# A change to a kernel

A Trainium2 kernel in Tile. Each change is traced through the code before it is run; then its result is given, and at the end why.

## The inputs

From the reference program:

~~~python
D_MODEL = 1024
BATCH = 1
SEQ = 512
DEPTH = 2
GRID_W = 64
CTX_LEN = 256
N_MOD = 9
D_FF = 2816
DEEPNORM_ALPHA = (2.0 * DEPTH) ** 0.25
DEEPNORM_BETA = (8.0 * DEPTH) ** -0.25
LN_EPS = 1e-6
GLA_HEADS = 4
GLA_DK = 32
GLA_DV = 64
GLA_GATE_RANK = 16
GLA_GATE_TAU = 16.0
GLA_CHUNK = 64
GLA_W = GLA_HEADS * GLA_DV
SWA_Q_HEADS = 8
SWA_KV_HEADS = 2
SWA_HEAD_DIM = 64
SWA_WINDOW = 128
SWA_BLOCK = 128
SWA_W = SWA_Q_HEADS * SWA_HEAD_DIM
ROPE_BASE = 10000.0
RWKV_HEADS = 4
RWKV_N = 64
RWKV_DECAY_RANK = 64
RWKV_A_RANK = 64
RWKV_GATE_RANK = 128
RWKV_GN_EPS = 64e-5
RWKV_W = RWKV_HEADS * RWKV_N
RWKV_SIZES = (RWKV_W, RWKV_W, RWKV_W, RWKV_DECAY_RANK, RWKV_DECAY_RANK,
              RWKV_A_RANK, RWKV_A_RANK, RWKV_GATE_RANK)
RWKV_IN = 3 * RWKV_W + 2 * RWKV_DECAY_RANK + 2 * RWKV_A_RANK + RWKV_GATE_RANK
D_IN = (2 * GLA_HEADS * GLA_DK + 2 * GLA_W + 2 * GLA_GATE_RANK
        + SWA_W + 2 * SWA_KV_HEADS * SWA_HEAD_DIM + RWKV_IN)
~~~

The reference program's inputs, by name, type and shape:

~~~text
x: float32 [1, 512, 1024]
c: float32 [1, 1024]
ctx: float32 [1, 256, 1024]
c_ctx: float32 [1024]
w_ada: float32 [2, 1024, 9216]
b_ada: float32 [2, 9216]
ffn1_wg: float32 [2, 1024, 2816]
ffn1_wu: float32 [2, 1024, 2816]
ffn1_wd: float32 [2, 2816, 1024]
ffn2_wg: float32 [2, 1024, 2816]
ffn2_wu: float32 [2, 1024, 2816]
ffn2_wd: float32 [2, 2816, 1024]
ln_g: float32 [2, 3, 1024]
ln_b: float32 [2, 3, 1024]
w_in: float32 [2, 1024, 2720]
w_out: float32 [2, 1024, 1024]
gla_gate_up: float32 [2, 2, 16, 128]
gla_gate_bias: float32 [2, 2, 128]
gla_norm_g: float32 [2, 256]
swa_sink: float32 [2, 8]
rwkv_mu: float32 [2, 1152]
rwkv_w0: float32 [2, 2, 256]
rwkv_w_up: float32 [2, 2, 64, 256]
rwkv_a0: float32 [2, 2, 256]
rwkv_a_up: float32 [2, 2, 64, 256]
rwkv_g_up: float32 [2, 128, 256]
rwkv_k_k: float32 [2, 256]
rwkv_k_a: float32 [2, 256]
rwkv_r_k: float32 [2, 4, 64]
rwkv_gn_g: float32 [2, 256]
rwkv_gn_b: float32 [2, 256]
~~~

## The kernel

This version passes the check below. Parts that the changes do not touch are left out, as marked.

~~~python
import math
from contextlib import ExitStack
import numpy as np
import concourse.bass as bass
import concourse.tile as tile
from concourse import mybir
F32 = mybir.dt.float32
F32R = mybir.dt.float32r
U32 = mybir.dt.uint32
AF = mybir.ActivationFunctionType
ALU = mybir.AluOpType
PSUM = bass.MemoryType.PSUM
DRAM = bass.MemoryType.DRAM
P = 128
D = 1024
KT = D // P
NX = 512
NC = 256
NT = NX + NC
DEPTH = 2
DFF = 2816
FT = DFF // P
GROUPS = (0, 4, 8, 12, 16, 19, 22)
GMAX = 5
NMOD = 9
ALPHA = (2.0 * DEPTH) ** 0.25
LN_EPS = 1e-6
GN_EPS = 64e-5
C0 = math.exp(-0.5)
TAU = 16.0
NEG = -1.0e30
V_BADA = 0
V_LNG = 72
V_LNB = 96
V_GB = 120
V_NG = 122
V_MU = 124
V_W0 = 133
V_A0 = 137
V_KK = 141
V_KA = 143
V_RK = 145
V_GG = 147
V_GNB = 149
V_SINK = 151
NV = 159
T_RW = 0
T_GQ = 9
T_GK = 10
T_GV = 11
T_GG = 13
T_GZ = 15
T_SQ = 16
T_SK = 20
T_SV = 21
NIN = 22
class Stream:
    def __init__(self, name, idx, n, side):
        self.name, self.idx, self.n, self.side = name, idx, n, side
        self.nb, self.nch, self.nseg = n // P, n // 32, n // 256
X = Stream("x", 0, NX, "left")
C = Stream("c", 1, NC, "right")
def _consts():
# ... lines 64 to 100 left out
    c["i16"] = np.tile(np.eye(16, dtype=f)[None], (P, 1, 1))
# ... lines 102 to 105 left out
    for lv in range(5):
# ... lines 107 to 137 left out
CONSTS = _consts()
class K:
    def __init__(self, ctx, tc, ins, out):
        self.ctx, self.tc, self.nc, self.ins, self.out = ctx, tc, tc.nc, ins, out
    def pool(self, es, name, side=None, bufs=1):
        return es.enter_context(self.tc.tile_pool(name=name, bufs=bufs, side=side))
    def setup(self):
# ... lines 145 to 147 left out
        self.stp = self.pool(ctx, "stp")
        self.open_psum(1, 2, 1)
        self.dp = ctx.enter_context(tc.tile_pool(name="dp", bufs=1, space=DRAM))
        X.up = self.pool(ctx, "upx")
        self.ces = ExitStack()
        C.up = self.pool(self.ces, "upc", "right")
        cc = self.cp.tile([P, KT, 2], F32, name="cc")
        nc.scalar.dma_start(cc, self.ins["cc"])
        self.sc = self.cp.tile([P, KT, 32], F32, name="sc")
# ... lines 157 to 161 left out
        for l in range(DEPTH):
            v = self.cp.tile([P, NV], F32, name=f"vec{l}")
            nc.scalar.dma_start(v, self.ins["vec"][l])
            self.vec.append(v)
            self.ms.append([self.cp.tile([P, KT, 2], F32, name=f"ms{l}_{i}") for i in range(NMOD)])
            d = self.cp.tile([P, 22], F32, name=f"dv{l}")
# ... lines 168 to 173 left out
        self.eps = self.cp.tile([P, 2], F32, name="eps")
# ... lines 175 to 178 left out
        self.im1 = {s.name: [self.dp.tile([16, 4160], F32, name=f"im1{s.name}{i}") for i in range(2)] for s in (X, C)}
        self.im2 = {s.name: [self.dp.tile([16, 4160], F32, name=f"im2{s.name}{i}") for i in range(2)] for s in (X, C)}
        self.nbatch = 0
        self.spill = {(s.name, l): self.dp.tile([P, KT, s.n], F32, name=f"spill{s.name}{l}")
                      for s in (X, C) for l in range(DEPTH)}
    def load_consts(self, pool, names):
        for n in names:
            t = pool.tile(list(CONSTS[n].shape), F32, name=f"c_{n}")
            self.nc.scalar.dma_start(t, self.ins[f"c_{n}"])
            self.c[n] = t
    def open_psum(self, ln, mm, mi):
        self.pes = ExitStack()
        self.nbank = {"ln": ln, "mm": mm, "mi": mi}
        self.pm = self.psum_pool(self.pes, f"pm{mm}")
    def psum_pool(self, es, name):
        return es.enter_context(self.tc.tile_pool(name=name, bufs=1, space=PSUM))
    def pln(self, name):
        return self.pm.tile([P, 512], F32, name=name, tag="ln", bufs=self.nbank["ln"])
    def pmm(self, name):
        return self.pm.tile([P, 512], F32, name=name, tag="mm", bufs=self.nbank["mm"])
    def weights(self, es, s, raw, n):
        self.wpool["f"] = (self.pool(es, f"wf{s.name}{len(self.wnames)}", s.side), raw, n)
        self.wnames.append(0)
    def dump(self, name, t, n):
        pass
    def mark(self, name):
        pass
    def ada_chunk(self, l, ch):
        nc = self.nc
        ps = self.pln(f"ada{l}_{ch}")
        for qt in range(4):
            w = self.wpool["f"][0].tile([P, 2, 256], F32, name=f"wa{l}_{ch}_{qt}", tag="wada", bufs=3)
# ... lines 211 to 216 left out
        r = self.wpool["f"][0].tile([P, 256], F32, name=f"adr{l}_{ch}", tag="adr", bufs=1)
# ... lines 218 to 226 left out
    def ada_some(self, n):
        self.credit += n
        while self.credit >= 1 and self.pending:
            self.credit -= 1
            self.ada_chunk(*self.pending.pop(0))
    def ada_need(self, l, i):
        while any(x[0] < l or (x[0] == l and x[1] // 4 <= i) for x in self.pending):
            self.ada_chunk(*self.pending.pop(0))
    def load_split(self, ap, k0, n, name, lane):
        nc = self.nc
        wp, nr, nw = self.wpool[lane]
        raw = wp.tile([P, 4, P], F32, name=f"r_{name}", tag="raw", bufs=nr)
        nc.sync.dma_start(raw[:, :n], ap[:, k0:k0 + n])
        hi = wp.tile([P, 4, P], F32R, name=f"h_{name}", tag="whi", bufs=nw)
        lo = wp.tile([P, 4, P], F32R, name=f"l_{name}", tag="wlo", bufs=nw)
        nc.scalar.activation(hi[:, :n], raw[:, :n], AF.Copy)
        self.nsplit += 1
        e = nc.vector if self.nsplit % 2 else nc.gpsimd
        e.tensor_tensor(lo[:, :n], raw[:, :n], hi[:, :n].bitcast(F32), ALU.subtract)
        return hi, lo
    def product(self, ps, ap, mh, ml, n, N, name, lane="f"):
        nc = self.nc
        step = 4 if n % 4 == 0 or n > 6 else (n + 1) // 2 if n > 4 else n
        for k0 in range(0, n, step):
            w = min(step, n - k0)
            hi, lo = self.load_split(ap, k0, w, f"{name}_{k0}", lane)
            for k in range(w):
                for a, (wt, mv) in enumerate(((hi, mh), (hi, ml), (lo, mh))):
                    kk = k0 + k
                    nc.tensor.matmul(ps[:, :N], wt[:, k, :], mv[kk][:, :N],
                                     start=kk == 0 and a == 0, stop=kk == n - 1 and a == 2)
    def split(self, hi, lo, src):
        self.nc.scalar.activation(hi, src, AF.Copy)
        self.nc.gpsimd.tensor_tensor(lo, src, hi.bitcast(F32), ALU.subtract)
    def new_u(self, s, nm):
        s.uh = [s.up.tile([P, s.n], F32R, name=f"uh{s.name}{k}_{nm}", tag=f"uh{k}") for k in range(KT)]
        s.ul = [s.up.tile([P, s.n], F32R, name=f"ul{s.name}{k}_{nm}", tag=f"ul{k}") for k in range(KT)]
    def mod_vectors(self, s, l, i, ln):
        nc = self.nc
        nm = f"{s.name}{l}_{i}"
        sh, sc = self.ms[l][3 * i][:, :, s.idx], self.ms[l][3 * i + 1][:, :, s.idx]
        A = self.cp.tile([P, KT], F32, name=f"A{nm}", tag="mvA", bufs=3)
        B = self.cp.tile([P, KT], F32, name=f"B{nm}", tag="mvB", bufs=3)
# ... lines 270 to 280 left out
    def gate_vector(self, s, l, i):
        g = self.cp.tile([P, KT], F32, name=f"gt{s.name}{l}_{i}", tag="gt", bufs=3)
        self.nc.vector.tensor_scalar(g, self.ms[l][3 * i + 2][:, :, s.idx], 1.0 if i == 1 else 0.5, None, ALU.mult)
        return g
    def modulate(self, s, j, t, A, B, pool):
        nc = self.nc
        uf = pool.tile([P, s.n], F32, name="uf", tag="uf", bufs=2)
        nc.vector.tensor_scalar(uf, t, A[:, j:j + 1], B[:, j:j + 1], ALU.mult, ALU.add)
        self.split(s.uh[j], s.ul[j], uf)
    def ffn(self, s, l, f, pool, r, between=0, pmm=None):
# ... lines 291 to 296 left out
        H = {}
        def hidden(m):
# ... lines 299 to 303 left out
            sg = pool.tile([P, n], F32, name="sg" + nm, tag="sg", bufs=2)
            nc.scalar.activation(sg, pg[:, :n], AF.Silu)
            nc.vector.tensor_tensor(sg, sg, pu[:, :n], ALU.mult)
            h = pool.tile([P, n], F32R, name="hh" + nm, tag="hh", bufs=GMAX)
            hlo = pool.tile([P, n], F32R, name="hl" + nm, tag="hl", bufs=GMAX)
# ... lines 309 to 325 left out
    def ln_stat(self, s, j, r, pool):
        nc = self.nc
        n = s.n
        if j == 0:
            s.acc1 = pool.tile([P, n], F32, name="acc1", tag="sg", bufs=2)
            s.acc2 = pool.tile([P, n], F32, name="acc2", tag="sg", bufs=2)
            s.shift = pool.tile([P, n], F32, name="shift", tag="shift")
# ... lines 333 to 339 left out
        else:
            sq = pool.tile([P, n], F32, name="sq", tag="uf", bufs=2)
# ... lines 342 to 344 left out
    def ln_apply(self, s, r, pool, emit):
# ... lines 346 to 355 left out
        ms = pool.tile([P, 4, q], F32, name="lnms", tag="uf", bufs=2)
# ... lines 357 to 370 left out
    def ln_next(self, s, l, i, ln, r, pool, rdst=None):
        nc = self.nc
        self.ada_need(l, 3 * i + 1)
        A, B = self.mod_vectors(s, l, i, ln)
        ll, li = ln
        ag = self.cp.tile([P, 2, KT], F32, name=f"ag{s.name}{l}_{i}", tag="ag", bufs=3)
# ... lines 377 to 379 left out
        def emit(j, t):
            self.modulate(s, j, t, A, B, pool)
            nc.scalar.activation(t, t, AF.Identity, scale=ag[:, 0, j:j + 1], bias=ag[:, 1, j:j + 1])
            if rdst is not None:
                nc.sync.dma_start(rdst[:, j, :], t)
        self.ln_apply(s, r, pool, emit)
    def ln_out(self, s, r, pool):
        nc = self.nc
        v = self.vec[DEPTH - 1]
        def emit(j, t):
            nc.scalar.activation(t, t, AF.Identity, scale=v[:, V_LNG + 16 + j:V_LNG + 17 + j],
                                 bias=v[:, V_LNB + 16 + j:V_LNB + 17 + j])
            nc.sync.dma_start(self.out[j * P:(j + 1) * P, :], t)
        self.ln_apply(s, r, pool, emit)
    def pmi(self, name):
        return self.pm.tile([P, 512], F32, name=name, tag="mi", bufs=self.nbank["mi"])
    def inproj(self, s, l, m, bank=None):
        ps = (bank or self.pmi)(f"pi{s.name}{l}_{m}")
        self.product(ps, self.ins["win"][l, m], s.uh, s.ul, KT, s.n, f"i{s.name}{l}_{m}", "m")
        return ps
    def rw_feature(self, s, l, m, pool, dst, bank):
# ... lines 401 to 403 left out
        F = pool.tile([P, n + 2], F32, name=f"rwF{l}_{m}", tag="rwF")
        S = pool.tile([P, n], F32, name=f"rwS{l}_{m}", tag="rwS")
# ... lines 406 to 412 left out
    def rwkv(self, s, l, wy, y, state, psm=None, psi=None):
# ... lines 414 to 416 left out
        nm = f"{s.name}{l}"
        self.mark("rwkv" + nm)
        alone = psm is not None
        with ExitStack() as es:
            fp = self.pool(es, f"rwf{nm}", s.side)
            sp = self.pool(es, f"rws{nm}", s.side)
            if psm is None:
                pp = self.psum_pool(es, f"rwp{nm}")
                psm = lambda name: pp.tile([P, 512], F32, name=name, tag="l", bufs=4)
            self.load_consts(fp, ("rwm", "lvm", "rst64", "i16"))
            wup = fp.tile([P, 256], F32, name="wup")
            aup = fp.tile([P, 256], F32, name="aup")
            gup = fp.tile([P, 256], F32, name="gup")
# ... lines 430 to 432 left out
            T = [{}, {}]
            if l == 0:
                z = sp.tile([P, 520], F32, name="zero", tag="GM")
# ... lines 436 to 438 left out
            def feature(name, m, p=None):
                t = fp.tile([P, n], F32, name=f"{name}_{m}", tag=name, bufs=1 if p is None else 2)
                self.rw_feature(s, l, m, sp, t, psi)
                for q in ((0, 1) if p is None else (p,)):
                    T[q][name] = t
                return t
            class Lane:
                pass
            def lane(p):
                ln = Lane()
                ln.p, ln.T, ln.y, ln.psm = p, T[p], y[p], psm
                ln.w = (wup, aup, gup)
                ln.sp, ln.wy, ln.VU, ln.vts, ln.seen, ln.seenp, ln.state = sp, wy, None, set(), set(), set(), state
                return ln
            def project(p):
                kx = feature("kx", 2 + p, p)
                k = fp.tile([P, n], F32, name=f"kk{p}", tag="kk", bufs=2)
                sq = sp.tile([P, n], F32, name=f"ksq{p}", tag="rwS")
# ... lines 457 to 472 left out
            def others():
                project(1)
                if wy:
                    feature("zg", 8)
                    nc.scalar.activation(T[0]["zg"], T[0]["zg"], AF.Sigmoid)
# ... lines 478 to 480 left out
            for p in range(2):
                ln = lane(p)
                if wy:
                    T[p]["pr"] = fp.tile([P, n], F32, name=f"pr{p}", tag="pr")
# ... lines 485 to 490 left out
                if wy:
                    self.rw_out(s, l, ln)
                    self.dump(f"{s.name}mix{6 + p}_{l}", ln.y, n)
    def rw_values(self, ln, nm, seg, dst):
        nc = self.nc
        pv = ln.psm("tv" + nm)
        for a in range(2):
            t0 = seg * 256 + a * P
            nc.tensor.transpose(pv[:, a * P:(a + 1) * P], ln.T["vv"][:, t0:t0 + P], self.c["ident"])
        for d in dst:
            for c2 in range(2):
                hs = slice(64 * c2, 64 * c2 + 64)
                nc.scalar.activation(ln.VU[hs, d, c2::2].rearrange("p a h t -> p a (h t)"),
                                     pv[hs, :256].rearrange("p (a t) -> p a t", a=2), AF.Copy)
    def rw_inverse16(self, s, ln, GM, Xt, new):
# ... lines 506 to 512 left out
        B = GM[:, :, :, :, 1, :].rearrange("p d h a t -> p (d h a) t")
# ... lines 514 to 516 left out
        N, M = sq16(new("sg", [272], 2)), new("sg", [272], 2)
# ... lines 518 to 521 left out
        Y = new("TY", [512])
        T = Y[:, 272:336]
# ... lines 524 to 526 left out
        AX = mybir.AxisListType.X
# ... lines 528 to 546 left out
        O = sq16(new("sg", [272], 2))
# ... lines 548 to 553 left out
    def rw_batch(self, s, l, ln, segs, end):
        nc, c = self.nc, self.c
        vec, dv = self.vec[l], self.dv[l]
        p, T, sp, wy, y = ln.p, ln.T, ln.sp, ln.wy, ln.y
        wup, aup, _ = ln.w
        nm = f"{s.name}{l}{p}{segs[0]}"
        self.mark("  batch" + nm)
        W = 256
        sl = [slice(g * W, g * W + W) for g in segs]
        pc = slice(p * P, (p + 1) * P)
        H = [slice(0, 64), slice(64, 128)]
        def new(tag, shape, bufs=1):
            return sp.tile([P] + shape, F32, name=f"{tag}{nm}", tag=tag, bufs=bufs)
# ... lines 567 to 575 left out
        VU = [ln.VU[:, i] for i in vi]
        KB = new("KB", [2, 2, 4, 64])
        kt, bt = KB[:, :, :, 0::3, :], KB[:, :, :, 1:3, :]
        KR = new("KR", [2, 12, 64])
        L = new("L", [2, W])
        er = new("er", [2, 4, 65])
        HB = new("HB", [2, 2, 4, 64])
        rst = c["rst64"].rearrange("p c t -> p (c t)")
# ... lines 584 to 595 left out
        DC = []
# ... lines 597 to 601 left out
        nc.scalar.activation(L, L, AF.Exp, scale=C0)
# ... lines 603 to 628 left out
        GM = new("GM", [2, 2, 2, 6, 64])
# ... lines 630 to 655 left out
        R = new("KB", [2, 2, 2, 2, 64])
        pt = ln.psm("kap" + nm)
# ... lines 658 to 668 left out
                nc.tensor.transpose(pt[:, :, ch, :], HB[:, d, ch // 2, i:i + 2].rearrange("p s t -> p (s t)"), c["ident"])
            nc.scalar.activation(GM[:, d, :, :, 4:6, :].rearrange("p h a c t -> p (h a) (c t)"),
                                 pt.rearrange("p h (a c) t -> p (h a) (c t)", c=2), AF.Copy)
        pa = ln.psm("av" + nm).rearrange("p (d a h t) -> p d a h t", d=2, a=2, h=2)
# ... lines 673 to 680 left out
        for lv in range(2):
            ML = new("ML", [512]).rearrange("p (i t) -> p i t", t=64)
            nc.gpsimd.tensor_tensor(ML, GM[:, :, :, :, 1, :].rearrange("p d h a t -> p (d h a) t"),
                                    c["lvm"][:, lv].unsqueeze(1).to_broadcast([P, 8, 64]), ALU.mult)
            TT = new("TY", [512]).rearrange("p (i t) -> p i t", t=64)
# ... lines 686 to 690 left out
            Y = new("TY", [512]).rearrange("p (i t) -> p i t", t=64)
# ... lines 692 to 708 left out
        RP = new("HB", [2, 2, 4, 64])
        PSI = new("L", [2, 4, 64])
# ... lines 711 to 747 left out
        py = None
# ... lines 749 to 752 left out
        for n in range(4):
# ... lines 754 to 767 left out
            if not fin:
                if s is C and end and n == 3:
                    zn = self.stp.tile([P, 2, 64], F32, name=f"Z{nm}{n}", tag=f"Zst{p}")
                else:
                    zn = sp.tile([P, 2, 64], F32, name=f"Z{nm}{n}", tag="Z", bufs=2)
                nc.vector.tensor_tensor(zn, pz[:, n], PSI[:, :, n, :], ALU.add)
                z = zn
        ln.state[p] = z
# ... lines 776 to 780 left out
    def rw_out(self, s, l, ln):
        nc, c = self.nc, self.c
        vec = self.vec[l]
        n, p, T, y, sp = s.n, ln.p, ln.T, ln.y, ln.sp
        sq = sp.tile([P, n], F32, name=f"rosq{l}{p}", tag="rwS")
# ... lines 786 to 801 left out
        pg = ln.psm("rog")
        nc.tensor.matmul(pg[:, :n], ln.w[2][:, p * P:(p + 1) * P], T["zg"], start=True, stop=True)
        nc.vector.tensor_tensor(y, y, pg[:, :n], ALU.mult)
    def gla(self, s, l, wy, o, state, es, psm, side, psi=None):
        nc, c = self.nc, self.c
        vec, dv = self.vec[l], self.dv[l]
        n, nb, nch = s.n, s.nb, s.nch
        nm = f"{s.name}{l}"
        self.mark("gla" + nm)
        if True:
            fp = self.pool(es, f"glf{nm}", side)
            sp = self.pool(es, f"gls{nm}", side)
            full = lambda t, b=1, pool=sp: pool.tile([P, n], F32, name=f"{t}{nm}", tag=t, bufs=b)
            self.load_consts(fp, ("glm", "rst32"))
            rst = c["rst32"].rearrange("p c t -> p (c t)")[:, :n]
            gu = fp.tile([48, 256], F32, name="ggu")
            nc.sync.dma_start(gu, self.ins["ggu"][l])
            ps = self.inproj(s, l, T_GZ, psi)
            z = fp.tile([48, n], F32, name="glz", tag="glz")
# ... lines 821 to 828 left out
            vtok = fp.tile([P, nb, 256], F32, name="glvt")
            for m in range(2):
                ps = self.inproj(s, l, T_GV + m, psi)
                v = full("glQS", 2)
                nc.vector.tensor_copy(v, ps[:, :n])
                pt = psm("glvt").rearrange("p (a t) -> p a t", t=P)
                for tb in range(nb):
                    nc.tensor.transpose(pt[:, tb, :], v[:, tb * P:(tb + 1) * P], c["ident"])
                nc.scalar.activation(vtok[:, :, m * P:(m + 1) * P], pt[:, :nb, :], AF.Copy)
            gate = []
            if wy:
                for m in range(2):
                    ps = self.inproj(s, l, T_GG + m, psi)
                    g = full(f"glg{m}", 1, fp)
                    nc.scalar.activation(g, ps[:, :n], AF.Silu)
                    gate.append(g)
            yield
            lg, cum = [], []
            for d in range(2):
                a, e = full("gla_a"), full("gla_e")
                x = fp.tile([P, n], F32, name=f"glx{d}")
                pg = psm("glz")
                nc.tensor.matmul(pg[:, :n], gu[:, d * P:(d + 1) * P], z, start=True, stop=True)
                nc.scalar.activation(a, pg[:, :n], AF.Abs, bias=vec[:, V_GB + d:V_GB + d + 1])
                nc.scalar.activation(x, pg[:, :n], AF.Relu, scale=-1.0, bias=dv[:, 20 + d:21 + d])
                nc.scalar.activation(a, a, AF.Exp, scale=-1.0)
                nc.scalar.activation(e, a, AF.Ln, bias=1.0)
                nc.vector.tensor_tensor(x, x, e, ALU.add)
                cm = fp.tile([P, n], F32, name=f"glc{d}")
                if d == 0:
                    nc.vector.tensor_tensor_scan(cm, rst, x, 0.0, ALU.mult, ALU.add)
                else:
                    nc.vector.tensor_tensor_scan(cm[:, ::-1], rst, x[:, ::-1], 0.0, ALU.mult, ALU.add)
                lg.append(x)
                cum.append(cm)
            cv = lambda a: a.rearrange("p (c t) -> p c t", t=32)
            qd, Sall = [], []
            for d in range(2):
                cm = cum[d]
                ed = full("gla_e")
                nc.scalar.activation(ed, cm, AF.Exp, scale=-1.0 / TAU)
                if wy:
                    Q = fp.tile([P, n], F32, name=f"glqd{d}")
                    nc.gpsimd.tensor_tensor(Q, q, ed, ALU.mult)
                    qd.append(Q)
                end = 31 if d == 0 else 0
                Dc = sp.tile([P, nch], F32, name=f"glD{d}", tag="glD", bufs=2)
                nc.vector.tensor_copy(Dc, cv(ed)[:, :, end])
                kh = full("gla_a")
                nc.vector.tensor_tensor(cv(kh), cv(cm)[:, :, end:end + 1].to_broadcast([P, nch, 32]), cv(cm), ALU.subtract)
                nc.scalar.activation(kh, kh, AF.Exp, scale=-1.0 / TAU)
                nc.vector.tensor_tensor(kh, kh, k, ALU.mult)
                kt = sp.tile([P, nb, P], F32, name=f"glkt{d}", tag="glkt")
                pt = psm("glkt").rearrange("p (a t) -> p a t", t=P)
                for tb in range(nb):
                    nc.tensor.transpose(pt[:, tb, :], kh[:, tb * P:(tb + 1) * P], c["ident"])
                nc.scalar.activation(kt, pt[:, :nb, :], AF.Copy)
                U = sp.tile([P, nb, 4, 64], F32, name=f"glU{d}", tag="glU")
                for c4 in range(4):
                    pu = psm("glU").rearrange("p (a t) -> p a t", t=64)
                    rs = slice(32 * c4, 32 * c4 + 32)
                    for tb in range(nb):
                        for h in range(4):
                            nc.tensor.matmul(pu[32 * h:32 * h + 32, tb, :], kt[rs, tb, 32 * h:32 * h + 32],
                                             vtok[rs, tb, 64 * h:64 * h + 64], start=True, stop=True)
                    nc.scalar.activation(U[:, :, c4, :], pu[:, 0:nb, :], AF.Copy)
                U = U.rearrange("p a b c -> p (a b) c")
                S = fp.tile([P, nch, 64], F32, name=f"glS{d}")
                order = list(range(nch)) if d == 0 else list(range(nch - 1, -1, -1))
                if s is C:
                    nc.gpsimd.memset(S[:, order[0], :], 0.0)
                else:
                    nc.gpsimd.tensor_copy(S[:, order[0], :], state["S", d])
                for a, b in zip(order, order[1:] + [None]):
                    if b is None:
                        if s is X:
                            break
                        dst = self.stp.tile([P, 64], F32, name=f"glSe{d}_{l}", tag=f"glSe{d}")
                        state["S", d] = dst
                    else:
                        dst = S[:, b, :]
                    nc.vector.scalar_tensor_tensor(dst, S[:, a, :], Dc[:, a:a + 1], U[:, a, :], ALU.mult, ALU.add)
                Sall.append(S)
            if not wy:
                return
            Acc = fp.tile([P, 4, nb, 32], F32, name="glA", tag="glz")
            cf, cb = cum
            def level(K_, Q_, lv):
                for h in range(4):
                    pa = psm("glA")[:, 0:32 * nb].rearrange("p (a t) -> p a t", t=32)
                    hs = slice(32 * h, 32 * h + 32)
                    for tb in range(nb):
                        for c4 in range(4):
                            ts = slice(tb * P + c4 * 32, tb * P + c4 * 32 + 32)
                            nc.tensor.matmul(pa[32 * c4:32 * c4 + 32, tb, :], K_[hs, ts], Q_[hs, ts], start=True, stop=True)
                    m = c["glm"][:, lv].unsqueeze(1).to_broadcast([P, nb, 32])
                    if lv == 0:
                        nc.vector.tensor_tensor(Acc[:, h], pa, m, ALU.mult)
                    else:
                        nc.vector.copy_predicated(Acc[:, h], m.bitcast(U32), pa)
            Q2 = full("glQS", 2)
            nc.gpsimd.tensor_scalar(Q2, q, 2.0, None, ALU.mult)
            level(k, Q2, 0)
            for lv in range(5):
                hb = 1 << lv
                v4 = lambda a: a.rearrange("p (m s t) -> p m s t", s=2, t=hb)
                QS = full("glQS", 2)
                sh = [P, n // (2 * hb), hb]
                if lv == 0:
                    nc.gpsimd.tensor_copy(v4(QS)[:, :, 0, :], v4(lg[1])[:, :, 0, :])
                    nc.gpsimd.tensor_copy(v4(QS)[:, :, 1, :], v4(lg[0])[:, :, 1, :])
                    KS = k
                else:
                    KS = full("glKS", 2)
# ... lines 943 to 949 left out
                    nc.vector.tensor_tensor(KS, KS, k, ALU.mult)
                nc.scalar.activation(QS, QS, AF.Exp, scale=-1.0 / TAU)
                nc.gpsimd.tensor_tensor(QS, QS, q, ALU.mult)
                level(KS, QS, lv + 1)
            for c4 in range(4):
                rs = slice(32 * c4, 32 * c4 + 32)
                po = psm("glPV")[:, 0:64 * nb].rearrange("p (b a t) -> p b a t", b=2, a=nb)
                for p in range(2):
                    for tb in range(nb):
                        for h2 in range(2):
                            h = 2 * p + h2
                            nc.tensor.matmul(po[64 * h2:64 * h2 + 64, p, tb, :], vtok[rs, tb, 64 * h:64 * h + 64],
                                             Acc[rs, h, tb, :], start=True, stop=True)
                for p in range(2):
                    ov = o[p].rearrange("p (a c t) -> p a c t", c=4, t=32)[:, :, c4, :]
                    nc.scalar.activation(ov, po[:, p], AF.Copy)
            for p in range(2):
                po = psm("glSQ").rearrange("p (c t) -> p c t", t=32)
                for ch in range(nch):
                    for d in range(2):
                        for h2 in range(2):
                            hs = slice(32 * (2 * p + h2), 32 * (2 * p + h2) + 32)
                            ts = slice(ch * 32, ch * 32 + 32)
                            nc.tensor.matmul(po[64 * h2:64 * h2 + 64, ch, :], Sall[d][hs, ch, :], qd[d][hs, ts],
                                             start=d == 0, stop=d == 1)
                nc.vector.tensor_tensor(o[p], o[p], po[:, :nch].rearrange("p c t -> p (c t)"), ALU.add)
                sq = full("gla_e")
                nc.scalar.activation(sq, o[p], AF.Square)
                pr = psm("glrms")
# ... lines 979 to 984 left out
    def swa(self, s, l, wy, o, state, es, psm, pss, side, psi=None):
# ... lines 986 to 988 left out
        n, nb = s.n, s.nb
        nm = f"{s.name}{l}"
        self.mark("swa" + nm)
        if True:
# ... lines 993 to 996 left out
            def rope(a):
                ps = psm("rope")
                nc.tensor.matmul(ps, c["prm"], a, start=True, stop=True)
                t = sp.tile([P, NX], F32, name="ropet", tag="ropet", bufs=1)
                nc.vector.tensor_tensor(t, ps, c["sin"], ALU.mult)
                nc.gpsimd.tensor_tensor(a, a, c["cos"], ALU.mult)
                nc.vector.tensor_tensor(a, a, t, ALU.add)
            def stacked(a, m, name):
                t = fp.tile([P, 2, 2, m], F32R, name=name + nm)
                for g in range(2):
                    src = a[64 * g:64 * g + 64, :m]
                    own, other = slice(64 * g, 64 * g + 64), slice(64 - 64 * g, 128 - 64 * g)
                    for hs in (own, other):
                        nc.scalar.activation(t[hs, g, 0], src, AF.Copy)
                    nc.vector.tensor_tensor(t[own, g, 1], src, t[own, g, 0].bitcast(F32), ALU.subtract)
                    nc.gpsimd.tensor_tensor(t[other, g, 1], src, t[own, g, 0].bitcast(F32), ALU.subtract)
                return t
            kv = self.stp if s is C else fp
            ps = self.inproj(s, l, T_SK, psi)
            k = kv.tile([P, n], F32, name=f"swk{nm}", tag="swk" + s.name)
# ... lines 1017 to 1020 left out
            v = sp.tile([P, n], F32, name="swv", tag="swv", bufs=1)
            nc.scalar.activation(v, ps[:, :n], AF.Copy)
            vtok = kv.tile([P, nb, P], F32, name=f"swvt{nm}", tag="swvt" + s.name)
            pt = psm("swvt").rearrange("p (a t) -> p a t", t=P)
            for tb in range(nb):
                nc.tensor.transpose(pt[:, tb, :], v[:, tb * P:(tb + 1) * P], c["ident"])
# ... lines 1027 to 1032 left out
            KC = stacked(state["k"], NC, "swKC")
            KX = stacked(k, n, "swKX") if s is X else None
            sink8 = fp.tile([P, 8], F32, name="swsk" + nm)
            nc.vector.tensor_scalar(sink8, vec[:, V_SINK:V_SINK + 8], 1.0 / sc, None, ALU.mult)
            def queries(j):
                ps = self.inproj(s, l, T_SQ + j, psi)
                q = sp.tile([P, n], F32, name=f"swq{j}", tag="swq", bufs=1)
# ... lines 1040 to 1042 left out
                QS = sp.tile([P, 2, n], F32R, name=f"swQS{j}", tag="swQS", bufs=2)
# ... lines 1044 to 1050 left out
            for j in range(4):
                QS, nxt = nxt, queries(j + 1) if j < 3 else None
                for qb in range(nb):
# ... lines 1054 to 1057 left out
                    PT = sp.tile([P, 2, 5, P], F32, name="swPT", tag="swPT")
                    for g in range(2):
                        h = j + 4 * g
                        qs = QS[:, g, qb * P:(qb + 1) * P]
                        st = sp.tile([P, 4], F32, name="swst", tag="swst", bufs=4)
                        e = sp.tile([P, 642], F32, name="swSs", tag="swSs")
                        S = pss("swS")
# ... lines 1065 to 1088 left out
                                nc.tensor.transpose(pt[:, i, :], e[:, (b0 + i) * P:(b0 + i + 1) * P], c["ident"])
# ... lines 1090 to 1099 left out
    def mix(self, s, l, alone, state):
        wy = s is X or l < DEPTH - 1
        nm = f"{s.name}{l}"
        with ExitStack() as es:
            mo = [None] * KT
            def outs(name, js):
                if not wy:
                    return
                mp = self.pool(es, f"{name}{nm}", s.side)
                for j in js:
                    mo[j] = mp.tile([P, s.n], F32, name=f"mo{j}_{nm}")
            def bank(pool, tag, bufs, w=512):
                return lambda name: pool.tile([P, w], F32, name=name, tag=tag, bufs=bufs)
            if alone:
                outs("mo", range(KT))
                pp = self.psum_pool(es, "xp" + nm)
                pr, pt = bank(pp, "l", 2), bank(pp, "t", 2)
                side = "right" if s.side == "left" else "left"
                rw = self.rwkv(s, l, wy, mo[6:8], state, pr, pt)
                next(rw)
                with ExitStack() as e2:
                    pg = bank(self.psum_pool(e2, "xg" + nm), "g", 4)
                    gl = self.gla(s, l, wy, mo[0:2], state, e2, pg, side, pt)
                    next(rw)
                    next(gl)
# ... lines 1125 to 1133 left out
            else:
# ... lines 1135 to 1139 left out
                with ExitStack() as e2:
                    pp = self.psum_pool(e2, "glp" + nm)
                    for _ in self.gla(s, l, wy, mo[0:2], state, e2, bank(pp, "g", 4), s.side):
                        pass
                with ExitStack() as e2:
                    pp = self.psum_pool(e2, "swp" + nm)
                    self.swa(s, l, wy, mo[2:6], state, e2, bank(pp, "t", 2), bank(pp, "s", 1, 1024), s.side)
            self.mark("mixs" + nm)
            if wy:
# ... lines 1149 to 1165 left out
    def first(self, s, between):
        nc = self.nc
        with ExitStack() as es:
            rp = self.pool(es, f"r{s.name}0", s.side)
            pool = self.pool(es, f"f{s.name}0", s.side)
            r = [rp.tile([P, s.n], F32, name=f"r{s.name}0_{j}") for j in range(KT)]
            self.weights(es, s, 8 if s is C else 4, 3 if s is C else 2)
            self.ada_need(0, 1)
            A, B = self.mod_vectors(s, 0, 0, None)
# ... lines 1175 to 1179 left out
            with ExitStack() as e2:
                pmm = None
                if s is C:
                    pp = self.psum_pool(e2, "mmc")
                    pmm = lambda name: pp.tile([P, 512], F32, name=name, tag="mmc", bufs=2)
                self.ffn(s, 0, 0, pool, r, between, pmm)
            self.ln_next(s, 0, 1, (0, 0), r, pool, self.spill[s.name, 0])
    def rest(self, s, l, between):
        with ExitStack() as es:
            rp = self.pool(es, f"r{s.name}{l + 1}", s.side)
            pool = self.pool(es, f"f{s.name}{l + 1}", s.side)
            r = [rp.tile([P, s.n], F32, name=f"r{s.name}{l + 1}_{j}") for j in range(KT)]
# ... lines 1192 to 1205 left out
        state = [{} for _ in range(DEPTH)]
# ... lines 1207 to 1227 left out
    def cols(w):
        L, kk, mm = w.shape
        return w.reshape(L, kk // P, P, mm // P, P).transpose(0, 3, 2, 1, 4)
# ... lines 1231 to 1260 left out
    def put(c0, x):
        n = x.shape[1] // P
        v[:, :, c0:c0 + n] = x.reshape(DEPTH, n, P).transpose(0, 2, 1)
# ... lines 1264 to 1281 left out
def build(tc, ins, out):
    with ExitStack() as ctx:
        K(ctx, tc, ins, out).run()
def kernel(**inputs):
# ... lines 1286 to 1289 left out
    for name, a in layout(inputs).items():
        arrays[f"in_{name}"] = a
        ins[name] = nc.dram_tensor(f"in_{name}", a.shape, mybir.dt.from_np(a.dtype), kind="ExternalInput").ap()
    out = nc.dram_tensor("out_0", (D, NX), F32, kind="ExternalOutput").ap()
# ... lines 1294 to 1298 left out
~~~

## The check

Each version is built for the chip and then run in the instruction-level simulator with its race detector on. The run must end, and the outputs must be finite and agree with the reference within bounds. A version can fail by a data race, a semaphore race, a deadlock, NaN or inf, wrong values, a read of memory that it has not written, or a refusal by the build. The simulator fills memory that was never written with NaN and refuses most reads of bytes that still belong to an earlier tile. Tile gives a tile its slot at its first write; tiles of one tag take their slots in the order in which the code first writes them, while other ready work may be reordered; a deadlock over slots is found when the kernel is built. The race detector takes semaphore waits and drains, with what follows from them, as order. Queue order serves between TensorE's matmuls and transposes, except in the row-tile case below; on another engine it does not order a compute instruction's write after an earlier compute instruction's read, whatever the distance. It also counts as data races, when nothing orders them, two engines on one PSUM bank and 32-partition quadrant, reads included; two matmuls from different row tiles of one tiling mode into one bank and quadrant; and two Pool instructions in which different Q7 cores both read or both write the same 16 partitions, the cores being counted from each operand's start partition. A wait on an engine's compute instruction covers its earlier compute instructions. Most reads of SBUF or PSUM bytes last written under another tensor's name are refused, padding included.

## Change 1, to the kernel above

~~~diff
--- before.py
+++ after.py
@@ -813,7 +813,6 @@
             sp = self.pool(es, f"gls{nm}", side)
             full = lambda t, b=1, pool=sp: pool.tile([P, n], F32, name=f"{t}{nm}", tag=t, bufs=b)
             self.load_consts(fp, ("glm", "rst32"))
-            rst = c["rst32"].rearrange("p c t -> p (c t)")[:, :n]
             gu = fp.tile([48, 256], F32, name="ggu")
             nc.sync.dma_start(gu, self.ins["ggu"][l])
             ps = self.inproj(s, l, T_GZ, psi)
@@ -843,9 +842,10 @@
                     nc.scalar.activation(g, ps[:, :n], AF.Silu)
                     gate.append(g)
             yield
+            cv = lambda a: a.rearrange("p (c t) -> p c t", t=32)
             lg, cum = [], []
             for d in range(2):
-                a, e = full("gla_a"), full("gla_e")
+                a, e = full("glKS", 2), full("gla_e")
                 x = fp.tile([P, n], F32, name=f"glx{d}")
                 pg = psm("glz")
                 nc.tensor.matmul(pg[:, :n], gu[:, d * P:(d + 1) * P], z, start=True, stop=True)
@@ -855,14 +855,14 @@
                 nc.scalar.activation(e, a, AF.Ln, bias=1.0)
                 nc.vector.tensor_tensor(x, x, e, ALU.add)
                 cm = fp.tile([P, n], F32, name=f"glc{d}")
+                rst = c["rst32"].rearrange("p c t -> p (c t)")[:, :n]
                 if d == 0:
                     nc.vector.tensor_tensor_scan(cm, rst, x, 0.0, ALU.mult, ALU.add)
                 else:
                     nc.vector.tensor_tensor_scan(cm[:, ::-1], rst, x[:, ::-1], 0.0, ALU.mult, ALU.add)
                 lg.append(x)
                 cum.append(cm)
-            cv = lambda a: a.rearrange("p (c t) -> p c t", t=32)
-            qd, Sall = [], []
+            kh, qd, D = [], [], []
             for d in range(2):
                 cm = cum[d]
                 ed = full("gla_e")
@@ -872,60 +872,79 @@
                     nc.gpsimd.tensor_tensor(Q, q, ed, ALU.mult)
                     qd.append(Q)
                 end = 31 if d == 0 else 0
-                Dc = sp.tile([P, nch], F32, name=f"glD{d}", tag="glD", bufs=2)
+                Dc = sp.tile([P, nch], F32, name=f"glD{d}")
                 nc.vector.tensor_copy(Dc, cv(ed)[:, :, end])
-                kh = full("gla_a")
-                nc.vector.tensor_tensor(cv(kh), cv(cm)[:, :, end:end + 1].to_broadcast([P, nch, 32]), cv(cm), ALU.subtract)
-                nc.scalar.activation(kh, kh, AF.Exp, scale=-1.0 / TAU)
-                nc.vector.tensor_tensor(kh, kh, k, ALU.mult)
-                kt = sp.tile([P, nb, P], F32, name=f"glkt{d}", tag="glkt")
-                pt = psm("glkt").rearrange("p (a t) -> p a t", t=P)
-                for tb in range(nb):
-                    nc.tensor.transpose(pt[:, tb, :], kh[:, tb * P:(tb + 1) * P], c["ident"])
-                nc.scalar.activation(kt, pt[:, :nb, :], AF.Copy)
-                U = sp.tile([P, nb, 4, 64], F32, name=f"glU{d}", tag="glU")
-                for c4 in range(4):
-                    pu = psm("glU").rearrange("p (a t) -> p a t", t=64)
-                    rs = slice(32 * c4, 32 * c4 + 32)
+                D.append(Dc)
+                h = fp.tile([P, n], F32, name=f"glkh{d}")
+                nc.vector.tensor_tensor(cv(h), cv(cm)[:, :, end:end + 1].to_broadcast([P, nch, 32]), cv(cm), ALU.subtract)
+                nc.scalar.activation(h, h, AF.Exp, scale=-1.0 / TAU)
+                nc.vector.tensor_tensor(h, h, k, ALU.mult)
+                kh.append(h)
+            def double(w):
+                for d in range(2):
+                    Dv = D[d].rearrange("p (m s) -> p m s", s=2)
+                    kv = kh[d].rearrange("p (m s t) -> p m s t", s=2, t=w)
+                    bc = [P, n // (2 * w), w]
+                    nc.vector.tensor_tensor(kv[:, :, d], kv[:, :, d], Dv[:, :, 1 - d:2 - d].to_broadcast(bc), ALU.mult)
+                    if wy:
+                        qv = qd[d].rearrange("p (m s t) -> p m s t", s=2, t=w)
+                        nc.gpsimd.tensor_tensor(qv[:, :, 1 - d], qv[:, :, 1 - d], Dv[:, :, d:d + 1].to_broadcast(bc), ALU.mult)
+                    D2 = sp.tile([P, n // (2 * w)], F32, name=f"glD{d}_{w}")
+                    nc.vector.tensor_tensor(D2, Dv[:, :, 0], Dv[:, :, 1], ALU.mult)
+                    D[d] = D2
+            def states():
+                Sall = []
+                for d in range(2):
+                    kt = sp.tile([P, nb, P], F32, name=f"glkt{d}", tag="glkt")
+                    pt = psm("glkt").rearrange("p (a t) -> p a t", t=P)
+                    for tb in range(nb):
+                        nc.tensor.transpose(pt[:, tb, :], kh[d][:, tb * P:(tb + 1) * P], c["ident"])
+                    nc.scalar.activation(kt, pt[:, :nb, :], AF.Copy)
+                    U = psm("glU").rearrange("p (a t) -> p a t", t=64)
                     for tb in range(nb):
                         for h in range(4):
-                            nc.tensor.matmul(pu[32 * h:32 * h + 32, tb, :], kt[rs, tb, 32 * h:32 * h + 32],
-                                             vtok[rs, tb, 64 * h:64 * h + 64], start=True, stop=True)
-                    nc.scalar.activation(U[:, :, c4, :], pu[:, 0:nb, :], AF.Copy)
-                U = U.rearrange("p a b c -> p (a b) c")
-                S = fp.tile([P, nch, 64], F32, name=f"glS{d}")
-                order = list(range(nch)) if d == 0 else list(range(nch - 1, -1, -1))
-                if s is C:
-                    nc.gpsimd.memset(S[:, order[0], :], 0.0)
-                else:
-                    nc.gpsimd.tensor_copy(S[:, order[0], :], state["S", d])
-                for a, b in zip(order, order[1:] + [None]):
-                    if b is None:
-                        if s is X:
-                            break
-                        dst = self.stp.tile([P, 64], F32, name=f"glSe{d}_{l}", tag=f"glSe{d}")
-                        state["S", d] = dst
+                            nc.tensor.matmul(U[32 * h:32 * h + 32, tb, :], kt[:, tb, 32 * h:32 * h + 32],
+                                             vtok[:, tb, 64 * h:64 * h + 64], start=True, stop=True)
+                    S = fp.tile([P, nb, 64], F32, name=f"glS{d}")
+                    order = list(range(nb)) if d == 0 else list(range(nb - 1, -1, -1))
+                    if s is C:
+                        nc.gpsimd.memset(S[:, order[0], :], 0.0)
                     else:
-                        dst = S[:, b, :]
-                    nc.vector.scalar_tensor_tensor(dst, S[:, a, :], Dc[:, a:a + 1], U[:, a, :], ALU.mult, ALU.add)
-                Sall.append(S)
+                        nc.gpsimd.tensor_copy(S[:, order[0], :], state["S", d])
+                    for a, b in zip(order, order[1:] + [None]):
+                        if b is None:
+                            if s is X:
+                                break
+                            dst = self.stp.tile([P, 64], F32, name=f"glSe{d}_{l}", tag=f"glSe{d}")
+                            state["S", d] = dst
+                        else:
+                            dst = S[:, b, :]
+                        nc.vector.scalar_tensor_tensor(dst, S[:, a, :], D[d][:, a:a + 1], U[:, a, :], ALU.mult, ALU.add)
+                    Sall.append(S)
+                return Sall
             if not wy:
+                double(32)
+                double(64)
+                states()
                 return
-            Acc = fp.tile([P, 4, nb, 32], F32, name="glA", tag="glz")
+            G = 4 * nb
+            Acc = fp.tile([P, G, 32], F32, name="glA", tag="glz")
+            A = fp.tile([P, G, P], F32, name="glB")
             cf, cb = cum
             def level(K_, Q_, lv):
+                pa = psm("glA")[:, 0:32 * G].rearrange("p (a t) -> p a t", t=32)
                 for h in range(4):
-                    pa = psm("glA")[:, 0:32 * nb].rearrange("p (a t) -> p a t", t=32)
                     hs = slice(32 * h, 32 * h + 32)
                     for tb in range(nb):
                         for c4 in range(4):
                             ts = slice(tb * P + c4 * 32, tb * P + c4 * 32 + 32)
-                            nc.tensor.matmul(pa[32 * c4:32 * c4 + 32, tb, :], K_[hs, ts], Q_[hs, ts], start=True, stop=True)
-                    m = c["glm"][:, lv].unsqueeze(1).to_broadcast([P, nb, 32])
-                    if lv == 0:
-                        nc.vector.tensor_tensor(Acc[:, h], pa, m, ALU.mult)
-                    else:
-                        nc.vector.copy_predicated(Acc[:, h], m.bitcast(U32), pa)
+                            nc.tensor.matmul(pa[32 * c4:32 * c4 + 32, h * nb + tb, :], K_[hs, ts], Q_[hs, ts],
+                                             start=True, stop=True)
+                m = c["glm"][:, lv].unsqueeze(1).to_broadcast([P, G, 32])
+                if lv == 0:
+                    nc.vector.tensor_tensor(Acc, pa, m, ALU.mult)
+                else:
+                    nc.vector.copy_predicated(Acc, m.bitcast(U32), pa)
             Q2 = full("glQS", 2)
             nc.gpsimd.tensor_scalar(Q2, q, 2.0, None, ALU.mult)
             level(k, Q2, 0)
@@ -953,26 +972,55 @@
                 level(KS, QS, lv + 1)
             for c4 in range(4):
                 rs = slice(32 * c4, 32 * c4 + 32)
-                po = psm("glPV")[:, 0:64 * nb].rearrange("p (b a t) -> p b a t", b=2, a=nb)
-                for p in range(2):
+                nc.vector.tensor_copy(A[rs, :, rs], Acc[rs])
+            pa = psm("glA")[:, 0:32 * G].rearrange("p (a t) -> p a t", t=32)
+            for h in range(4):
+                hs = slice(32 * h, 32 * h + 32)
+                for tb in range(nb):
+                    for c4 in range(4):
+                        d, t0 = c4 % 2, tb * P
+                        t1 = t0 + 32 * (c4 ^ 1)
+                        nc.tensor.matmul(pa[32 * c4:32 * c4 + 32, h * nb + tb, :],
+                                         kh[d][hs, t0 + 32 * c4:t0 + 32 * c4 + 32], qd[d][hs, t1:t1 + 32],
+                                         start=True, stop=True)
+            for c4 in range(4):
+                rs = slice(32 * c4, 32 * c4 + 32)
+                nc.scalar.activation(A[rs, :, 32 * (c4 ^ 1):32 * (c4 ^ 1) + 32], pa[rs], AF.Copy)
+            double(32)
+            for p in range(2):
+                pa = psm("glA")[:, 0:128 * nb].rearrange("p (a t) -> p a t", t=64)
+                for h in (2 * p, 2 * p + 1):
+                    hs = slice(32 * h, 32 * h + 32)
                     for tb in range(nb):
-                        for h2 in range(2):
-                            h = 2 * p + h2
-                            nc.tensor.matmul(po[64 * h2:64 * h2 + 64, p, tb, :], vtok[rs, tb, 64 * h:64 * h + 64],
-                                             Acc[rs, h, tb, :], start=True, stop=True)
-                for p in range(2):
-                    ov = o[p].rearrange("p (a c t) -> p a c t", c=4, t=32)[:, :, c4, :]
-                    nc.scalar.activation(ov, po[:, p], AF.Copy)
+                        for d in range(2):
+                            t0, t1 = tb * P + 64 * d, tb * P + 64 - 64 * d
+                            nc.tensor.matmul(pa[64 * d:64 * d + 64, (h - 2 * p) * nb + tb, :],
+                                             kh[d][hs, t0:t0 + 64], qd[d][hs, t1:t1 + 64], start=True, stop=True)
+                for d in range(2):
+                    rs = slice(64 * d, 64 * d + 64)
+                    dst = A[rs, 2 * p * nb:2 * (p + 1) * nb, 64 - 64 * d:128 - 64 * d]
+                    if p:
+                        nc.vector.tensor_copy(dst, pa[rs])
+                    else:
+                        nc.scalar.activation(dst, pa[rs], AF.Copy)
+            double(64)
+            Sall = states()
             for p in range(2):
-                po = psm("glSQ").rearrange("p (c t) -> p c t", t=32)
-                for ch in range(nch):
+                po = psm("glPV")
+                for tb in range(nb):
+                    for h2 in range(2):
+                        h = 2 * p + h2
+                        nc.tensor.matmul(po[64 * h2:64 * h2 + 64, tb * P:(tb + 1) * P], vtok[:, tb, 64 * h:64 * h + 64],
+                                         A[:, h * nb + tb, :], start=True, stop=True)
+                nc.scalar.activation(o[p], po[:, :n], AF.Copy)
+                po = psm("glSQ")
+                for tb in range(nb):
                     for d in range(2):
                         for h2 in range(2):
                             hs = slice(32 * (2 * p + h2), 32 * (2 * p + h2) + 32)
-                            ts = slice(ch * 32, ch * 32 + 32)
-                            nc.tensor.matmul(po[64 * h2:64 * h2 + 64, ch, :], Sall[d][hs, ch, :], qd[d][hs, ts],
-                                             start=d == 0, stop=d == 1)
-                nc.vector.tensor_tensor(o[p], o[p], po[:, :nch].rearrange("p c t -> p (c t)"), ALU.add)
+                            nc.tensor.matmul(po[64 * h2:64 * h2 + 64, tb * P:(tb + 1) * P], Sall[d][hs, tb, :],
+                                             qd[d][hs, tb * P:(tb + 1) * P], start=d == 0, stop=d == 1)
+                nc.vector.tensor_tensor(o[p], o[p], po[:, :n], ALU.add)
                 sq = full("gla_e")
                 nc.scalar.activation(sq, o[p], AF.Square)
                 pr = psm("glrms")
~~~

### Trace

1. The hunks, in order.
- Hunk 1 removes the early `rst` view.
- Hunk 2 moves `cv` up and moves `a` from tag `gla_a` to tag `glKS` (2 slots).
- Hunk 3 rebuilds `rst` inside the loop and opens the lists `kh, qd, D`.
- Hunk 4 gives `Dc` and `kh` their own tiles and adds `double(w)` and `states()`. `U` stays in PSUM with a 128-row contraction. `Acc` becomes `[P, G, 32]` and `A` is a new `[P, G, P]` tile. `psm("glA")` moves out of the head loop in `level`.
- Hunk 5 fills `A` from `Acc` and from two new matmul groups into `glA` tiles, then rewrites `glPV` and `glSQ` on 128-token blocks.

2. Hunks 1 to 3. `rst` is only a view of `c["rst32"]`, but it is now looked up after the `yield`. Can another generator replace that entry in between? `rwkv` loads `("rwm", "lvm", "rst64", "i16")`, which excludes it. The loads of `swa` are left out. `a` takes both `glKS` slots for d = 0, 1 and is last read by `activation(e, a, AF.Ln, bias=1.0)`. The first `KS` comes at lv = 1 and reuses slot 0 after that read, so no slot cycle forms.

3. `double(w)` on X, with n = 512 and nch = 16. For w = 32, `Dv` is [P, 8, 2], `kv` is [P, 8, 2, 32] and `bc` is [P, 8, 32]; `D2` is [P, 8]. For w = 64, `Dv` is [P, 4, 2] and `D2` is [P, 4] = [P, nb]. On C the widths run 8, 4, 2 = nb.
For d = 0, keys of the first half take the second half's total and queries of the second half take the first half's total, which is the forward extension. For d = 1 it mirrors. All operands are in SBUF, so the GpSimd multiply is legal. Each `D2` is written before it is read, under the distinct names `glD{d}_{w}`.

4. `states()`. The transposes fill `pt[:, tb, :]`, 4 × 128 = 512 columns, one bank. The `U` matmuls read `kt[:, tb, 32*h:32*h+32]` and `vtok[:, tb, ...]` from partition 0 over 128 rows. They belong to one row tile and write quadrant h, columns 64·tb to 64·tb+63, so queue order serves. The `scalar_tensor_tensor` has one PSUM input, `U[:, a, :]`, with a < nb, all written. `memset` and `tensor_copy` on GpSimd touch only `S` and `stp` in SBUF. Two PSUM tiles per direction fit the 4 slots of tag `g`.

5. `level`, old form. `pa = psm("glA")` stood inside `for h in range(4)`, so each head had its own PSUM tile. Two live tiles never share a bank, and a reused slot waited for the VectorE read of the earlier tile. The move replaces the four per-head allocations and the four per-head VectorE reads, with their waits, by one of each.

6. `level`, new form, first call `level(k, Q2, 0)`. On X, G = 16, and `pa` spans 32 × 16 = 512 fp32 columns, exactly one 2 KiB bank. The operands are `K_[hs, ts], Q_[hs, ts]` with `hs = slice(32 * h, 32 * h + 32)`. The Trainium skill, "TensorE: Matmul & The Clock Gate", states that the row of the tile position comes from the partition at which the SBUF operands start and the column from the output's start partition. So h is the row tile and c4 the column tile, in 32 × 32 mode.
- h=0, tb=0, c4=0: tile (0, 0), quadrant 0, columns 0–31.
- h=0, tb=3, c4=3: tile (0, 96), quadrant 3, columns 96–127.
- h=1, tb=0, c4=0: tile (32, 0), quadrant 0, columns 128–159.
- h=2, tb=1, c4=2: tile (64, 64), quadrant 2, columns 288–319.
- h=3, tb=3, c4=3: tile (96, 96), quadrant 3, columns 480–511.

Every quadrant of this one bank is written by all four row tiles.

7. Does anything order h=0, tb=3, c4=0 against h=1, tb=0, c4=0? Both write quadrant 0 of the same bank from row tiles 0 and 32, at disjoint columns (96–127 and 128–159). No instruction of another engine lies between them: the only reader, `tensor_tensor(Acc, pa, m, ALU.mult)`, follows all 64 matmuls. Both read the same tiles `k` and `Q2`, whose waits are met at the first matmul and say nothing of TensorE completion. Tile gives two TensorE writes into one PSUM tile queue order only, and the check does not accept queue order across row tiles of one tiling mode. The Trainium skill, "PSUM — Partial Sum Buffer", states that different row tiles may not access one bank at the same time, that software must synchronise them, and that such writes raise a collision. The pair is therefore an unordered bank-and-quadrant conflict, fixed in the instruction stream.

8. When is it met? `wy = s is X or l < DEPTH - 1` holds for both streams at l = 0. On C, G = 8, 256 columns, and the same four row tiles share the bank. The first `level` call of the first `gla` in layer 0 contains the conflict, as do the five later levels.

9. The off-diagonal 32-blocks. `kh[d][hs, ...]` and `qd[d][hs, ...]` again start at 32·h and write one `pa`, which repeats the fault. The indices are right: c4=0 pairs forward keys 0–31 with queries 32–63, and c4=1 pairs backward keys 32–63 with queries 0–31.

10. The 64-blocks. For p=0, h = 0 and 1 both write `pa[0:64]` and `pa[64:128]` of one tile from row tiles 0 and 32, a third instance. The evacuation uses one engine per tile, ScalarE for p=0 and VectorE for p=1, so those reads are separate.

11. Coverage of `A`. Rows 0–31 get columns 0–31 from `Acc`, 32–63 from the c4^1 copy and 64–127 from d=0. Rows 96–127 get 96–127, 64–95 and 0–63. All 128 columns are written before `glPV` reads them.

12. `glPV` contracts 128 rows from partition 0, one row tile. In `glSQ` each h2 has its own row tile and its own 64 output partitions, so no quadrant sees two row tiles. Each tb group, start at d=0 and stop at d=1, closes before the next opens.

13. Space. `A` adds 16 × 128 × 4 = 8192 bytes per partition and `kh` adds 4096. `S` shrinks from 8192 to 2048 for both directions, the 4096 of `glU` and the 2048 of `gla_a` go unless left-out lines still use that tag. The net is about zero, and the total cannot be formed because `mix` and `run` are partly left out.

14. Weighing. Shapes, operand rules, coverage and slot use close, so the build should accept the kernel. The conflict of steps 6 to 8 is present on every schedule and comes before those of steps 9 and 10. The forecast is a data race between matmuls of different row tiles in the `glA` bank, at the change from h=0 to h=1 in `level(k, Q2, 0)`.

Verdict before the run: it fails with a data race (chance of passing: 4 in 100).

### Result

The version failed with a data race.

~~~text
PsumBankConflict: PSUM bank conflict (core 0): PE WRITE(glA_5173) and the earlier PE WRITE(glA_5173) both use PSUM bank 4, partitions 0-31, and nothing orders them: the earlier instruction is PE instruction #3156 and engine PE is only synchronized with PE instructions through #3125. PSUM collision: two Tensor Engine matmuls from different row tiles (stationary operands at SBUF partitions 0 and 32, tiling mode 32x32) write the same PSUM bank quadrant (partitions 0-31 and 0-31) without ordering. The PE array runs different row tiles of one tiling mode concurrently; on trn2 this is NRT error 1004 (PSUM_COLLISION) at 4 or more fp32 columns per matmul and silently wrong sums at 1-2 columns.
Prior Instruction I-5178 :  PE Matmult out=[dt.float32@glA_5173_set+32:[[512, 32], [1, 32]]] in=[dt.float32@glQSc0_5171_set+128:[[256, 32], [1, 32]], dt.float32@glkc0_4919_set+128:[[256, 32], [1, 32]]] start_tensor_calc=True stop_tensor_calc=True tile_size=(32, 32) tile_position=(0, 0) 
Current Instruction I-5182 :  PE Matmult out=[dt.float32@glA_5173_set+64:[[512, 32], [1, 32]]] in=[dt.float32@glQSc0_5171_set+8192:[[256, 32], [1, 32]], dt.float32@glkc0_4919_set+8192:[[256, 32], [1, 32]]] start_tensor_calc=True stop_tensor_calc=True tile_size=(32, 32) tile_position=(32, 0) 
~~~

## Trying a fix

Step 7 found it, and step 8 its stream C form. With `nb` 2, `glA_5173_set+32` is h=0, tb=1, c4=0 at tile (0, 0), and `+64` is h=1, tb=0, c4=0 at (32, 0), in bank 4. Steps 9 and 10 repeat it; each head needs its own PSUM tile.

~~~diff
--- before.py
+++ after.py
@@ -933,17 +933,18 @@
             cf, cb = cum
             def level(K_, Q_, lv):
-                pa = psm("glA")[:, 0:32 * G].rearrange("p (a t) -> p a t", t=32)
+                m = c["glm"][:, lv].unsqueeze(1).to_broadcast([P, nb, 32])
                 for h in range(4):
+                    pa = psm("glA")[:, 0:32 * nb].rearrange("p (a t) -> p a t", t=32)
                     hs = slice(32 * h, 32 * h + 32)
                     for tb in range(nb):
                         for c4 in range(4):
                             ts = slice(tb * P + c4 * 32, tb * P + c4 * 32 + 32)
-                            nc.tensor.matmul(pa[32 * c4:32 * c4 + 32, h * nb + tb, :], K_[hs, ts], Q_[hs, ts],
+                            nc.tensor.matmul(pa[32 * c4:32 * c4 + 32, tb, :], K_[hs, ts], Q_[hs, ts],
                                              start=True, stop=True)
-                m = c["glm"][:, lv].unsqueeze(1).to_broadcast([P, G, 32])
-                if lv == 0:
-                    nc.vector.tensor_tensor(Acc, pa, m, ALU.mult)
-                else:
-                    nc.vector.copy_predicated(Acc, m.bitcast(U32), pa)
+                    ah = Acc[:, h * nb:(h + 1) * nb]
+                    if lv == 0:
+                        nc.vector.tensor_tensor(ah, pa, m, ALU.mult)
+                    else:
+                        nc.vector.copy_predicated(ah, m.bitcast(U32), pa)
             Q2 = full("glQS", 2)
             nc.gpsimd.tensor_scalar(Q2, q, 2.0, None, ALU.mult)
@@ -974,6 +975,6 @@
                 rs = slice(32 * c4, 32 * c4 + 32)
                 nc.vector.tensor_copy(A[rs, :, rs], Acc[rs])
-            pa = psm("glA")[:, 0:32 * G].rearrange("p (a t) -> p a t", t=32)
             for h in range(4):
+                pa = psm("glA")[:, 0:32 * nb].rearrange("p (a t) -> p a t", t=32)
                 hs = slice(32 * h, 32 * h + 32)
                 for tb in range(nb):
@@ -981,27 +982,27 @@
                         d, t0 = c4 % 2, tb * P
                         t1 = t0 + 32 * (c4 ^ 1)
-                        nc.tensor.matmul(pa[32 * c4:32 * c4 + 32, h * nb + tb, :],
+                        nc.tensor.matmul(pa[32 * c4:32 * c4 + 32, tb, :],
                                          kh[d][hs, t0 + 32 * c4:t0 + 32 * c4 + 32], qd[d][hs, t1:t1 + 32],
                                          start=True, stop=True)
-            for c4 in range(4):
-                rs = slice(32 * c4, 32 * c4 + 32)
-                nc.scalar.activation(A[rs, :, 32 * (c4 ^ 1):32 * (c4 ^ 1) + 32], pa[rs], AF.Copy)
+                for c4 in range(4):
+                    rs = slice(32 * c4, 32 * c4 + 32)
+                    nc.scalar.activation(A[rs, h * nb:(h + 1) * nb, 32 * (c4 ^ 1):32 * (c4 ^ 1) + 32], pa[rs], AF.Copy)
             double(32)
             for p in range(2):
-                pa = psm("glA")[:, 0:128 * nb].rearrange("p (a t) -> p a t", t=64)
                 for h in (2 * p, 2 * p + 1):
+                    pa = psm("glA")[:, 0:64 * nb].rearrange("p (a t) -> p a t", t=64)
                     hs = slice(32 * h, 32 * h + 32)
                     for tb in range(nb):
                         for d in range(2):
                             t0, t1 = tb * P + 64 * d, tb * P + 64 - 64 * d
-                            nc.tensor.matmul(pa[64 * d:64 * d + 64, (h - 2 * p) * nb + tb, :],
+                            nc.tensor.matmul(pa[64 * d:64 * d + 64, tb, :],
                                              kh[d][hs, t0:t0 + 64], qd[d][hs, t1:t1 + 64], start=True, stop=True)
-                for d in range(2):
-                    rs = slice(64 * d, 64 * d + 64)
-                    dst = A[rs, 2 * p * nb:2 * (p + 1) * nb, 64 - 64 * d:128 - 64 * d]
-                    if p:
-                        nc.vector.tensor_copy(dst, pa[rs])
-                    else:
-                        nc.scalar.activation(dst, pa[rs], AF.Copy)
+                    for d in range(2):
+                        rs = slice(64 * d, 64 * d + 64)
+                        dst = A[rs, h * nb:(h + 1) * nb, 64 - 64 * d:128 - 64 * d]
+                        if p:
+                            nc.vector.tensor_copy(dst, pa[rs])
+                        else:
+                            nc.scalar.activation(dst, pa[rs], AF.Copy)
             double(64)
             Sall = states()
~~~

Every `glA` tile now has one row tile, and its slot is reused only after its readers. On X the level and 32-block tiles use 128 columns and the 64-block tiles 256. No SBUF tile grows. `glSQ` keeps its row tiles in separate quadrants. The new arithmetic of `double`, the 128-row `states` and `glPV` has not been run to the end, and the left-out lines may hide another fault, but the recounted indices and coverage agree. Chance of passing: 86 in 100.

The patched version passed the check.

The run confirms that a `glA` tile per head removes the race, and the check finds no other fault in the patched version; it was not run on a chip. The patch cures the fault. It gives up the shared tile: each level again has four VectorE reads, and the 32-blocks have sixteen ScalarE copies instead of four. The hunks for steps 9 and 10 were not run alone, so that they were needed is not proven.

## Why change 1 failed

The rule that decides the case is in the Trainium skill, "PSUM — Partial Sum Buffer": matmuls from different row tiles of one tiling mode must not write one bank and quadrant unsynchronised, and queue order does not serve. Before the change, `pa = psm("glA")` inside the head loop gave each head a tile of its own.

Each matmul writes 32 fp32 columns, above the 4 at which the message gives error 1004, so a chip would be harmed too (not run).

The trace in hindsight. Steps 6 and 7 decided it: the row tile follows `hs`, and four row tiles share one bank. Step 8 placed it in layer 0 and covered C, which is the stream the message names; step 7 had worked the X columns.

Steps 2 and 13 rested on left-out lines of `swa`, `mix` and `run`; the first result settles that the build accepted the kernel, space included. The faults of steps 9 and 10 were not reached (not run); the patched version does not have them, since each head takes its own `glA` tile in both groups. Its pass also bears out the indices and coverage of steps 3, 4, 11 and 12.

To carry over. When a change merges per-head PSUM tiles into one tile, check the start partition of each matmul's SBUF operands. Matmuls from different row tiles of one tiling mode need different banks, different quadrants or a wait or an explicit drain that orders them, and disjoint columns of one bank do not separate them.
